# Down projection restructured: seven Strassen-Winograd stages with a new PSUM bank plan, whole-row weight loads, in-place operand sums and a new prefetch loop

A Trainium2 kernel in Tile, reviewed for correctness before it was run.

## The reference

~~~python
import jax, jax.numpy as jnp
from jax import lax
import numpy as np
D_MODEL = 1024
BATCH = 1
SEQ = 128
DEPTH = 1
DEC_BATCH = 1
DEC_SEQ = 512
PAST_LEN = 128
GRID_W = 64
HEAD_DIM = 64
ATTN_DIM = D_MODEL // 2
N_HEADS = ATTN_DIM // HEAD_DIM
N_KV = 2
KV_GROUP = N_HEADS // N_KV
KV_DIM = N_KV * HEAD_DIM
CONV_DIM = D_MODEL - ATTN_DIM
CONV_WIDTH = 3
D_FF = -(-(8 * D_MODEL) // (3 * 256)) * 256
IN_DIM = ATTN_DIM + 2 * KV_DIM + 3 * CONV_DIM
ROT_PAIRS = HEAD_DIM // 4
ROPE_THETA = 10000.0
Q_BLOCK = 128
RMS_EPS = 1e-6
kernel_name = "hymba_diffusion_prefix_step"
def _rms(x, g):
    xf = x.astype(jnp.float32)
    y = xf * lax.rsqrt(jnp.mean(xf * xf, axis=-1, keepdims=True) + RMS_EPS)
    return (y * g.astype(jnp.float32)).astype(x.dtype)
def _axial_rope_tables(n_tokens, dtype):
    rows = n_tokens // GRID_W
    row = jnp.repeat(jnp.arange(rows, dtype=jnp.float32), GRID_W)
    col = jnp.tile(jnp.arange(GRID_W, dtype=jnp.float32), rows)
    inv = 1.0 / (ROPE_THETA ** (jnp.arange(ROT_PAIRS, dtype=jnp.float32) / ROT_PAIRS))
    ang = jnp.stack([row[:, None] * inv, col[:, None] * inv], axis=1)
    return jnp.cos(ang).astype(dtype), jnp.sin(ang).astype(dtype)
def _apply_rope(x, cos, sin):
    b, s, h, _ = x.shape
    xr = x.reshape(b, s, h, 2, 2, ROT_PAIRS)
    x1, x2 = xr[..., 0, :], xr[..., 1, :]
    c = cos[None, :, None]
    sn = sin[None, :, None]
    out = jnp.stack([x1 * c - x2 * sn, x1 * sn + x2 * c], axis=-2)
    return out.reshape(b, s, h, HEAD_DIM)
def _block_attention(q, k, v):
    b, s = q.shape[:2]
    nb = s // Q_BLOCK
    qb = q.reshape(b, nb, Q_BLOCK, N_KV, KV_GROUP, HEAD_DIM).transpose(1, 0, 2, 3, 4, 5)
    scale = HEAD_DIM ** -0.5
    def one_block(qblk):
        sc = jnp.einsum("bqkgd,btkd->bkgqt", qblk, k).astype(jnp.float32) * scale
        p = jax.nn.softmax(sc, axis=-1).astype(v.dtype)
        return jnp.einsum("bkgqt,btkd->bqkgd", p, v)
    out = lax.map(one_block, qb)
    return out.transpose(1, 0, 2, 3, 4, 5).reshape(b, s, ATTN_DIM)
def _short_conv(u, w):
    up = jnp.pad(u, ((0, 0), (1, 1), (0, 0)))
    return w[0] * up[:, :-2] + w[1] * up[:, 1:-1] + w[2] * up[:, 2:]
def _mixer(h, rope, ctx_k, ctx_v, w_in, q_norm, k_norm, conv_w, attn_out_norm, conv_out_norm, w_out):
    b, s, _ = h.shape
    proj = h @ w_in
    q, k, v, gb, gc, u = jnp.split(
        proj, np.cumsum([ATTN_DIM, KV_DIM, KV_DIM, CONV_DIM, CONV_DIM]).tolist(), axis=-1)
    q = _rms(q.reshape(b, s, N_HEADS, HEAD_DIM), q_norm)
    k = _rms(k.reshape(b, s, N_KV, HEAD_DIM), k_norm)
    v = v.reshape(b, s, N_KV, HEAD_DIM)
    if rope is None:
        attn = _block_attention(q, k, v)
    else:
        cos, sin = rope
        q_r = _apply_rope(q, cos, sin)
        k_r = _apply_rope(k, cos, sin)
        k_all = jnp.concatenate([ctx_k, k_r], axis=1)
        v_all = jnp.concatenate([ctx_v, v], axis=1)
        attn = _block_attention(q_r, k_all, v_all)
    y_conv = gb * _short_conv(gc * u, conv_w)
    merged = jnp.concatenate([_rms(attn, attn_out_norm), _rms(y_conv, conv_out_norm)], axis=-1)
    return merged @ w_out, k, v
def _layer(x, cond, rope, ctx_k, ctx_v, norm_mix, norm_ffn, w_ada, b_ada, w_in, q_norm, k_norm,
           conv_w, attn_out_norm, conv_out_norm, w_out, w_gate_up, w_down):
    mod = (jax.nn.silu(cond) @ w_ada + b_ada)[:, None, :]
    sh1, sc1, g1, sh2, sc2, g2 = jnp.split(mod, 6, axis=-1)
    h = _rms(x, norm_mix) * (1 + sc1) + sh1
    mix, k, v = _mixer(h, rope, ctx_k, ctx_v, w_in, q_norm, k_norm, conv_w,
                       attn_out_norm, conv_out_norm, w_out)
    x = x + g1 * mix
    h2 = _rms(x, norm_ffn) * (1 + sc2) + sh2
    gate, up = jnp.split(h2 @ w_gate_up, 2, axis=-1)
    x = x + g2 * ((jax.nn.silu(gate) * up) @ w_down)
    return x, k, v
def setup_inputs(seed: int = 0) -> dict:
    key = jax.random.key(seed)
    ks = jax.random.split(key, 20)
    f = jnp.float32
    nrm = lambda k, shape, s: jax.random.normal(k, shape, f) * s
    return {
        "x_prompt": nrm(ks[0], (BATCH, SEQ, D_MODEL), 1.0),
        "x_sample": nrm(ks[1], (DEC_BATCH, DEC_SEQ, D_MODEL), 1.0),
        "c": nrm(ks[2], (DEC_BATCH, D_MODEL), 1.0),
        "cache_k": nrm(ks[3], (DEC_BATCH, DEPTH, PAST_LEN, N_KV, HEAD_DIM), 1.0),
        "cache_v": nrm(ks[4], (DEC_BATCH, DEPTH, PAST_LEN, N_KV, HEAD_DIM), 1.0),
        "c_ctx": nrm(ks[5], (D_MODEL,), 1.0),
        "norm_mix": 1.0 + nrm(ks[6], (DEPTH, D_MODEL), 0.02),
        "norm_ffn": 1.0 + nrm(ks[7], (DEPTH, D_MODEL), 0.02),
        "w_ada": nrm(ks[8], (DEPTH, D_MODEL, 6 * D_MODEL), 0.5 * D_MODEL ** -0.5),
        "b_ada": nrm(ks[9], (DEPTH, 6 * D_MODEL), 0.02),
        "w_in": nrm(ks[10], (DEPTH, D_MODEL, IN_DIM), D_MODEL ** -0.5),
        "q_norm": 1.0 + nrm(ks[11], (DEPTH, HEAD_DIM), 0.02),
        "k_norm": 1.0 + nrm(ks[12], (DEPTH, HEAD_DIM), 0.02),
        "conv_w": nrm(ks[13], (DEPTH, CONV_WIDTH, CONV_DIM), CONV_WIDTH ** -0.5),
        "attn_out_norm": 1.0 + nrm(ks[14], (DEPTH, ATTN_DIM), 0.02),
        "conv_out_norm": 1.0 + nrm(ks[15], (DEPTH, CONV_DIM), 0.02),
        "w_out": nrm(ks[16], (DEPTH, D_MODEL, D_MODEL), D_MODEL ** -0.5),
        "w_gate_up": nrm(ks[17], (DEPTH, D_MODEL, 2 * D_FF), D_MODEL ** -0.5),
        "w_down": nrm(ks[18], (DEPTH, D_FF, D_MODEL), D_FF ** -0.5),
    }
def reference(x_prompt, x_sample, c, cache_k, cache_v, c_ctx, norm_mix, norm_ffn, w_ada, b_ada,
              w_in, q_norm, k_norm, conv_w, attn_out_norm, conv_out_norm, w_out, w_gate_up, w_down):
    rope = _axial_rope_tables(x_sample.shape[1], x_sample.dtype)
    cond_ctx = c_ctx[None, :]
    xp = x_prompt
    xs = x_sample
    new_k, new_v = [], []
    for l in range(DEPTH):
        params = (norm_mix[l], norm_ffn[l], w_ada[l], b_ada[l], w_in[l], q_norm[l], k_norm[l],
                  conv_w[l], attn_out_norm[l], conv_out_norm[l], w_out[l], w_gate_up[l], w_down[l])
        xp, k_l, v_l = _layer(xp, cond_ctx, None, None, None, *params)
        new_k.append(k_l)
        new_v.append(v_l)
        xs, _, _ = _layer(xs, c, rope, cache_k[:, l], cache_v[:, l], *params)
    ctx_k = jnp.stack(new_k, axis=1)
    ctx_v = jnp.stack(new_v, axis=1)
    return (xp, xs, ctx_k, ctx_v)
_drawn_inputs = setup_inputs
def setup_inputs(seed=0):
    import zlib
    import numpy as np
    out = dict(_drawn_inputs(seed))
    spreads = {}
    factors = {'norm_mix': 2.856,
     'norm_ffn': 8.0,
     'q_norm': 8.0,
     'k_norm': 3.159,
     'attn_out_norm': 8.0,
     'conv_out_norm': 8.0}
    for name, (base, spread) in spreads.items():
        noise = np.random.default_rng([zlib.crc32(name.encode()), seed]).standard_normal(out[name].shape)
        drawn = base * np.exp(spread * noise) if base else spread * noise
        out[name] = __import__('jax').numpy.asarray(drawn.astype(out[name].dtype))
    for name, factor in factors.items():
        out[name] = (out[name] * factor).astype(out[name].dtype)
    return out
~~~

## The kernel before

This version passed the check below.

Parts that the change does not touch are left out, as marked.

~~~python
import itertools
from contextlib import ExitStack
import concourse.bass as bass
import concourse.tile as tile
from concourse import mybir
from concourse.masks import make_identity
from concourse._compat import with_exitstack
F32 = mybir.dt.float32
F32R = mybir.dt.float32r
AF = mybir.ActivationFunctionType
ALU = mybir.AluOpType
AX = mybir.AxisListType
P = 128
D = 1024
KD = D // P
NL = 4
NT = 5
TOK = NT * P
CTX = 4
HD = 64
NH = 8
NKV = 2
GRP = NH // NKV
DFF = 2816
NF = DFF // P
HALF = TOK // 2
NKEY = 640
EPS = 1e-6
CG = 32
SOQ = [0, -300, -300, -300]
P1SEQ = 'm h a 0 1 2 3 4'
P1PRE = ('r0 r1 r2 x0 r3 x1 v0 x2 a0 w0 x3 m0 r4 h00 a1 q02 q01 x4 q00 m1 h01 h10 a2 q03 h11 p0 q04 c0')
XB = 3
XTE = [0, 1, 0, 1, 1, 1, 0, 1, 1, 0]
SEQ = ('k1 c0 q4 k4 C0 k0 K4 Q4 q0 a0 k2 F1 a1 t0 K0 k3 K1 o0 t1 F1 Q0 K2 o1 K3 F1 S0.0 F1 F1 S0.1 F1 q1 '
       'F1 F1 S1.0 F1 T0.0 S1.1 T0.1 F1 T0.2 O0.0 O0.1 S2.0 O0.2 T1.0 F1 T1.1 O1.0 S2.1 T1.2 F1 Q1 F1 '
       'S3.0 F1 r4 O1.1 F1 O1.2 F1 T2.0 F1 T2.1 S3.1 T2.2 F1 q2 F1 O2.0 F1 O2.1 S4.0 O2.2 T3.0 F1 T3.1 '
       'F1 S4.1 O3.0 F1 T3.2 O3.1 F1 S5.0 F1 O3.2 T4.0 F1 T4.1 S5.1 F1 F1 T4.2 O4.0 O4.1 F1 S6.0 O4.2 '
       'T5.0 F1 T5.1 S6.1 F1 O5.0 F1 O5.1 r0 T5.2 F1 F1 Q2 S7.0 O5.2 q3 T6.0 F1 T6.1 F1 O6.0 T6.2 S7.1 '
       'F1 F1 O6.1 S8.0 O6.2 F1 T7.0 F1 F1 S8.1 T7.1 O7.0 F1 F1 T7.2 S9.0 F1 O7.1 F1 O7.2 T8.0 F1 T8.1 '
       'F1 S9.1 O8.0 F1 F1 O8.1 T8.2 F1 T9.0 S10.0 O8.2 F1 T9.1 O9.0 F1 Q3 S10.1 T9.2 O9.1 r1 F1 S11.0 '
       'F1 T10.0 O9.2 F1 F1 S11.1 T10.1 F1 F1 F1 O10.0 S12.0 T10.2 O10.1 T11.0 F1 O10.2 T11.1 F1 S12.1 '
       'T11.2 O11.0 O11.1 F1 O11.2 F1 F1 T12.0 S13.0 F1 T12.1 O12.0 S13.1 F1 T12.2 F1 O12.1 r2 S14.0 '
       'T13.0 F1 F1 O12.2 T13.1 S14.1 F1 F1 O13.0 T13.2 S15.0 O13.1 F1 T14.0 O13.2 S15.1 F1 F1 F1 T14.1 '
       'O14.0 F1 F1 F1 T15.0 O14.1 T14.2 F1 T15.1 F1 F1 F1 O14.2 F1 O15.0 T15.2 F1 O15.1 O15.2')
GB = 6
SOP = [20, 0]
CPP = 50
GSP = 30
GSN = -100
BSE = 60
AOP = 9
NPLAIN = 2
DLA = 5
DTM = 3
DSP = 0
RLA = 8
RLB = 13
G2S = (0, 3)
QEV = '00001'
PPO = ''
RSP = 0
CRP = '0e'
PX = 2
DSI = 0
PT = 2
PRB = 4
PHB = 2
XP = 50
XPL = 400
GSE = 0
TAT = (0, 1)
AWB = 4
AO = 6
SOON = 640
SOW = -850
NA = [0, 1]
QTB = 3
WFB = 3
WHB = 4
AHEAD = 3
OSQ = 2
AFB = 4
LOADS = [0, 0, 0, 0, 2, 1, -1, 0, 3, 3, 2, 2]
O_Q, O_K, O_GB, O_GC, O_U = 0, 512, 768, 1280, 1792
def build(ctx, tc, x_prompt, x_sample, c, cache_k, cache_v, c_ctx, norm_mix, norm_ffn, w_ada, b_ada,
          w_in, q_norm, k_norm, conv_w, attn_out_norm, conv_out_norm, w_out, w_gate_up, w_down,
          rope_c, rope_s, o_prompt, o_sample, o_k, o_v):
    nc = tc.nc
    act, dve, pool, pe, sp = nc.scalar, nc.vector, nc.gpsimd, nc.tensor, nc.sync
    pools = {}
    where = {}
    def open_pool(name, side, names):
        g = tc.tile_pool(name=name, bufs=1, side=side, reuse_waits="tile")
        pools[name] = (g, g.__enter__())
        for n in names.split():
            where[n] = name
    def open_psum(name, bufs):
        g = tc.tile_pool(name=name, bufs=1, space=bass.MemoryType.PSUM, reuse_waits="tile")
        pools["psum"] = (g, g.__enter__())
        pbufs.clear()
        pbufs.update(bufs)
    def close_pool(name):
        pools[name][0].__exit__(None, None, None)
# ... lines 105 to 107 left out
    def T(tag, shape, dt=F32, bufs=1):
        seq[0] += 1
        return pools[where.get(tag, "A")][1].tile(list(shape), dt, tag=tag, bufs=bufs, name=f"{tag}_{seq[0]}")
    def PB(shape=(P, 512), dt=F32, tag="t"):
        seq[0] += 1
        if kept.get(tag):
            w = kept[tag].pop()
            n = 1
            for y in shape[1:]:
                n *= y
            w = w[:, :n] if tag != "s" else w
            if tag != "s" and len(shape) > 2:
                names = "abc"[:len(shape) - 1]
                w = w.rearrange("p (" + " ".join(names) + ") -> p " + " ".join(names), **dict(zip(names, shape[1:])))
            return w
        return pools["psum"][1].tile(list(shape), dt, tag=tag, bufs=pbufs[tag], name=f"p{tag}_{seq[0]}")
    def PS2():
        return PB((P, 2, 512), tag="s")
    def T2(shape, dt=F32):
        return T("t2", shape, dt, 2)
    def f32(ap):
        return ap.bitcast(F32)
    def early(n):
        return tc.high_priority(n)
    def split(hi, lo, src):
        act.activation(hi, src, AF.Copy)
        dve.tensor_tensor(lo, src, f32(hi), ALU.subtract)
    def mm3(out, lh, ll, rh, rl, start, stop, more=False):
        pe.matmul(out, lh, rh, start=start, stop=False, skip_group_check=more)
        pe.matmul(out, lh, rl, start=False, stop=False, skip_group_check=more)
        pe.matmul(out, ll, rh, start=False, stop=stop, skip_group_check=more)
    def rstd_of(ss, n, scale, extra=None, tag="rs"):
        w = ss.shape[1]
        ms = T("ms", (P, w), F32, 4)
        dve.tensor_scalar(ms, ss, scale, EPS, ALU.mult, ALU.add)
        r = T(tag, (P, w), F32, 6)
        pool.tensor_tensor(r, ms, neghalf[:, :w], ALU.pow)
        if extra is not None:
            dve.tensor_scalar_mul(r, r, extra)
        return r
    open_pool("A", "left", "")
    open_pool("F", "right", "of y oz ysum m0 g1 rs5 cp")
    open_pool("H", "right", " ".join(f"hH{k} hL{k}" for k in range(KD)))
    open_pool("B1", "left", "t2 tab selT identr ck cv")
    open_pool("B0", "left", "crow rows rows2 res x xT hF af")
    open_psum("pp1", {"t": 2, "c": 2, "s": 2})
    x_dram = [x_sample[0, t * P:(t + 1) * P, :] for t in range(NL)] + [x_prompt[0]]
# ... lines 155 to 158 left out
    wg = w_gate_up[0].rearrange("(k p) n -> p k n", p=P)
    wd = w_down[0].rearrange("(k p) n -> p k n", p=P)
    order, place, stream_at, phase = [], {}, [0], [0]
    def plan(key, src, ph=0, ring="w", gain=None):
        place[key] = len(order)
        order.append([key, src, ph, ring, gain, None])
    ops = [0]
    def op_load(e):
        f, name = e[0][1:]
        g, u = (order[place[x, f]][5] for x in "gu")
        a11, a12, a21, a22 = g[:, 0:4], g[:, 4:8], u[:, 0:4], u[:, 4:8]
        if name[0] == "S":
            if name == "S1":
                sums[f] = T("sx", (P, 2, 4, P), F32, 2)
            s13, s24 = sums[f][:, 0], sums[f][:, 1]
            src, x, y, op = {"S1": (s13, a21, a22, ALU.add), "S2": (s24, s13, a11, ALU.subtract),
                             "S3": (s13, a11, a21, ALU.subtract), "S4": (s24, a12, s24, ALU.subtract)}[name]
            with early(SOP[f >= NPLAIN]):
                dve.tensor_tensor(src, x, y, op)
        else:
            src = {"A11": a11, "A12": a12, "A21": a21, "A22": a22}[name]
        w = T(("wh", "wl")[ops[0] % 2], (P, 2, 4, P), F32R, WHB)
        ops[0] += 1
        with early(SOP[f >= NPLAIN]):
            split(w[:, 0], w[:, 1], src)
        e[5] = w
    sums = {}
    def load(e, later=False):
        key, src, ph, ring, gain, _ = e
        if ring == "op":
            op_load(e)
            return
        a, b = src.shape[1], src.shape[2]
        wf = T("aw", (P, a, b), F32, AWB) if ring == "a" else T("wf", (P, a, b), F32, WFB)
        sp.dma_start(wf, src)
        if ring in "af":
            e[5] = wf
            return
        if later:
            deferred.append((e, wf))
            return
        load_split(e, wf)
    deferred = []
    in_pre = [False]
    def load_split(e, wf):
        key, src, ph, ring, gain, _ = e
        a, b = src.shape[1], src.shape[2]
        wh = T(ring + "h", (P, a, b), F32R, WHB)
        wl = T(ring + "l", (P, a, b), F32R, WHB)
        if gain is None:
            with early(SOQ[key[1]] if key[0] == 'q' else SOW):
                split(wh, wl, wf)
        else:
            for i in range(a):
                g = vec[:, gain + i:gain + i + 1]
                act.activation(wh[:, i], wf[:, i], AF.Copy, scale=g)
                dve.scalar_tensor_tensor(wl[:, i], wf[:, i], g, f32(wh[:, i]), ALU.mult, ALU.subtract)
        e[5] = (wh, wl)
    def load_next(later=False):
        load(order[stream_at[0]], later)
        stream_at[0] += 1
    def W(key):
        p = place[key]
        while not in_pre[0] and stream_at[0] < len(order):
            nxt = order[stream_at[0]][0][0]
            ahead = AO if nxt == "o" else AOP if nxt in ("g", "u", "op") else AHEAD
            if stream_at[0] > p + ahead or order[stream_at[0]][2] > phase[0]:
                break
            load_next()
        assert order[p][5] is not None, key
        return order[p][5]
    V_MIX, V_FFN, V_AON, V_CON, V_CW = 48, 56, 64, 68, 72
    ADA = [(2, 0), (2, 1), (3, 0), (3, 1), (4, 0), (4, 1)]
    CONV = [(off, ct) for ct in range(4) for off in (O_GC, O_U, O_GB)]
# ... lines 233 to 236 left out
    ada_steps = [(sec, j, h) for sec, j in ADA for h in range(4)]
    for n, (off, ct) in enumerate(CONV + [(None, 0)]):
        if off is not None:
            plan(("conv", off, ct), wi[:, :, off + ct * P:off + (ct + 1) * P])
        for sec, j, h in ada_steps[2 * n:2 * n + 2 if off is not None else None]:
            col = sec * D + j * 512
            plan(("ada", sec, j, h), wa[:, 2 * h:2 * h + 2, col:col + 512], 1, "a")
    for j in range(2):
        for kp in range(4):
            plan(("o", j, kp), wo[:, 2 * kp:2 * kp + 2, j * 512:(j + 1) * 512], 2 * j, "w", V_AON + 2 * kp)
    PLAIN, PRODS = ("A11", "A12", "A21", "A22"), ("A11", "S1", "S2", "A12", "S3", "S4", "A22")
    def plan_raw(f, x, ph=3):
        col = f * P + (DFF if x == "u" else 0)
        plan((x, f), wg[:, :, col:col + P], ph, "f")
    def plan_ops(f, names, ph=3):
        for x in names:
# ... lines 253 to 258 left out
    crow = T("crow", (16, P))
    sp.dma_start(crow[0:8, :], c[0].rearrange("(r q) -> r q", q=P))
    sp.dma_start(crow[8:16, :], c_ctx.rearrange("(r q) -> r q", q=P))
    def ada1_load(k):
        out = []
        for h in range(2):
            wf = T("af", (P, 4, 2, P), F32, AFB)
            for i, col in enumerate((D + k * P, k * P)):
                sp.dma_start(wf[:, :, i], wa[:, 4 * h:4 * h + 4, col:col + P])
            out.append(wf)
            yield
        ada1[k] = out
# ... lines 271 to 285 left out
    def x_load():
        xt = T("x", (P, D), F32, NT)
        sp.dma_start(xt, x_dram[len(xs)])
        xs.append(xt)
    def ada1_next(n):
        for _ in range(n):
            next(loads, None)
    for a in LOADS:
        if a > 0:
            ada1_next(a)
        elif a < 0:
            load_next(True)
        else:
            x_load()
# ... lines 300 to 309 left out
    sel = T("sel", (P, CG))
    dve.tensor_reduce(sel, ident.rearrange("p (g c) -> p c g", c=CG), AX.X, ALU.add)
    selT = T("selT", (P, 2, P), F32R)
    def cond_mm(out, k, w):
        g = k % 4
        pe.matmul(out[CG * g:CG * (g + 1)], cp[:, k], w, start=(k < 4), stop=(k >= KD - 4), skip_group_check=True)
    vec = T("vec", (P, 84))
    nb = T("nb", (P, 2, KD))
# ... lines 318 to 507 left out
    KA = T("KA", (P, NKV, 768), F32R)
    KB = T("KB", (P, NKV, 768), F32R)
    VS = T("VS", (P, 6, NKV, 2, HD), F32R)
# ... lines 511 to 555 left out
    PADW = 644
    yf = T("y", (P, 4, PADW - 2))
    ysum = T("ysum", (P, PADW - 2))
    CH = [(0, 384), (384, 256)]
    PIECES = [(0, slice(0, 384), slice(0, 384), slice(1, 385)),
# ... lines 561 to 654 left out
    NFILL = 12 * 6 + 12
# ... lines 656 to 689 left out
    GRPS = [(0, 1), (2, 3), (4,)]
# ... lines 691 to 764 left out
    def ctx_o(v):
# ... lines 766 to 770 left out
        act.activation(e, ov, AF.Copy)
        att_add(CTX, v, e)
    def att_rms(t):
        sps = PB((P, 1))
# ... lines 775 to 784 left out
    def rms_of(t):
        if t == CTX or t >= 0:
            att_rms(t)
    steps = {"k": lambda t: ks.update({t: kv_mm(t)}), "K": lambda t: k_turn(ks.pop(t), 0 if t == CTX else t + 2),
             "q": lambda t: qs.update({t: q_split(t)}), "Q": lambda t: qT.__setitem__(t, q_turn(qs.pop(t))),
             "F": F, "c": lambda t: k_first(), "C": lambda t: k_turn(ks.pop("c"), 1),
             "a": ctx_s, "t": ctx_t, "o": ctx_o, "r": att_rms}
    for x in SEQ.split():
        if "." in x:
            n, i = (int(y) for y in x[1:].split("."))
            {"S": att_s, "T": att_t, "O": att_o}[x[0]](units[n], i)
        else:
            steps[x[0]](int(x[1:]))
    F(1000)
    close_pool("B2")
# ... lines 800 to 803 left out
    for x in PPO:
        for _ in range(1):
            kept[x] = [PS2() if x == "s" else PB(tag=x)]
    open_pool("X", "left", "x2 x2n g2 sx")
    open_pool("GT", "left", "gT")
    open_pool("Y1", "left", "B11 B21")
    open_pool("D", "right", "mix mH mL")
    phase[0] = 2
    if DSI:
        act.activation(warm, warm, AF.Silu)
    h2 = [T("gT", (P, 4, TOK), F32, 3) for _ in range(2)]
    LO, HI = slice(0, HALF), slice(HALF, TOK)
    FPOS = [(t + 1) * P for t in range(NL)] + [0]
    x2 = [None] * NT
    x2n = {}
    TORD = [[CTX] + list(range(NL))] * 2
    def h2_turn(t):
        cc = 1 if t == CTX else 0
        for g in range(2):
            tp = PB((P, 4, P))
            for i in range(4):
                k = 4 * g + i
                pe.transpose(tp[:, i], x2n[t][:, k * P:(k + 1) * P], ident)
            for i in range(4):
                k = 4 * g + i
                with early(XPL):
                    act.activation(h2[g][:, i, FPOS[t]:FPOS[t] + P], tp[:, i], AF.Identity,
                                   bias=modB[1][:, k, cc:cc + 1], scale=modA[1][:, k, cc:cc + 1])
    def mix_half(src):
        mh = T("mH", (P, 4, P), F32R, 4)
        ml = T("mL", (P, 4, P), F32R, 4)
        split(mh, ml, src)
        return mh, ml
    g2 = [T("g2", (P, D), F32, 2) for _ in range(2)]
    B, Bsrc = {}, {}
    B, Bsrc = {}, {}
    def b_tile(name):
        w = T("gT", (P, 2, 4, HALF), F32R, 3) if name == "B12" else T(name, (P, 2, 4, HALF), F32R)
        Bsrc[name] = w
        B[name] = [(w[:, 0, i], w[:, 1, i]) for i in range(4)]
    def b_split(name, src, c0, c1):
        if name not in B:
            b_tile(name)
        w = Bsrc[name][:, :, :, c0:c1]
        with early(BSE):
            split(w[:, 0], w[:, 1], src)
    def b_lo(c0, c1):
        for x in range(2):
            b_split(f"B{x + 1}1", h2[x][:, :, c0:c1], c0, c1)
    def b_hi(c0, c1):
        for x in range(2):
            b_split(f"B{x + 1}2", h2[x][:, :, HALF + c0:HALF + c1], c0, c1)
    def b_sums():
        ta, tb = (T("cu", (P, 4, HALF), F32, 3) for _ in range(2))
        b11, b21, b12, b22 = (h2[x][:, :, y] for y in (LO, HI) for x in range(2))
        for name, out, x, y in (("T1", ta, b12, b11), ("T2", ta, b22, ta), ("T3", tb, b22, b12), ("T4", ta, b21, ta)):
            dve.tensor_tensor(out, x, y, ALU.subtract)
            b_split(name, out, 0, HALF)
    for j in range(2):
        cols = slice(j * 512, (j + 1) * 512)
        for n, t in enumerate(TORD[j]):
            cc = 1 if t == CTX else 0
            c0 = t * P + (2 if t == CTX else 0)
            ms = [mix_ctx if t == CTX else mix_half(of[t]), mix_half(yf[:, :, c0:c0 + P])]
            ab = PS2()
            for half in range(2):
                for p in range(4):
                    wh, wl = W(("o", j, 2 * half + p // 2))
                    mm3(ab[:, half], ms[half][0][:, p], ms[half][1][:, p], wh[:, p % 2], wl[:, p % 2],
                        p == 0, p == 3)
                    if j == 1 and n >= 2 and (half, p) == TAT:
                        h2_turn(TORD[1][n - 2])
                        if n == 3:
                            b_lo(0, 256)
                        if n == 4:
                            with early(XPL):
                                b_lo(256, HALF)
                if j == 0 and CRP == f"{n}{'me'[half]}":
                    next(ada_gen, None)
                    conv_rms()
            if j == 0 and n == 1:
                att_rms(NL - 1)
            if j == 0:
                x2[t] = T("x2", (P, D), F32, NT)
                sp.dma_start(x2[t], x_dram[t])
            with early(XP if j == 0 else XPL):
                m = T("mix", (P, 512), F32, 2)
                act.activation(m, ab[:, 1], AF.Copy, scale=rB[t])
                dve.scalar_tensor_tensor(m, ab[:, 0], rA[t], m, ALU.mult, ALU.add)
                e = pool if j == 0 and n < PX else dve
                e.tensor_tensor(m, m, g1[cc][:, cols], ALU.mult)
                e.tensor_tensor(x2[t][:, cols], m, x2[t][:, cols], ALU.add)
            if j == 1:
                with early(XPL):
                    x2n[t] = T("x2n", (P, D), F32, 2)
                    ss = T("ss", (P, 1), F32, 6)
                    act.activation(x2n[t], x2[t], AF.Square, accum_out=ss)
                    r = rstd_of(ss, 1, 1.0 / D)
                    dve.tensor_scalar_mul(x2n[t], x2[t], r)
    close_pool("psum")
    open_psum("pp4", {"f": 6, "t": 2})
    close_pool("D")
    close_pool("F")
    open_pool("Y2", "left", "B22 T1 T2 T3 T4")
    open_pool("G", "right", "cg cu u2 p5 sg")
    for x in ("T1", "T2", "T3", "B22", "T4"):
        b_tile(x)
    st, pair, gdram, late = {}, [None, None], [], []
    gd_pool = tc.tile_pool(name="gd", bufs=1, space=bass.MemoryType.DRAM)
    gd = gd_pool.__enter__()
    def FB():
        return PB((P, 512), tag="f")
    def prod(out, f, a, b, start=True, stop=True, more=False):
        w = W(("op", f, a))
        for k in range(4):
            mm3(out[:, :HALF], w[:, 0, k], w[:, 1, k], *B[b][k], start and k == 0, stop and k == 3, more)
    def plain(f, bs, toks, between=None):
        ps = [FB(), FB()]
        for x, a in zip(ps, ("A1", "A2")):
            for i in (1, 2):
                prod(x, f, f"{a}{i}", bs[i - 1], i == 1, i == 2)
                if between and (a, i) == between[0]:
                    between[1]()
        if toks is LO:
# ... lines 928 to 938 left out
    def ff_out(f, cu):
        if f % 2 == 0:
            pair[1] = T("gT", (P, 2048), F32R, 3), cu
            g = pair[1][0][:, 0:768].rearrange("p (a t) -> p a t", a=2)
            src = cu[:, 0:384]
        else:
            g = pair[1][0][:, 768:2048].rearrange("p (a t) -> p a t", a=2)
            src = cu
        with early(GSP if f >= NPLAIN else GSN):
            split(g[:, 0], g[:, 1], src)
        if f % 2 == 0:
            return
        g, ca = pair[1]
        c_lo, c_hi = slice(P, 3 * P), slice(3 * P, TOK)
        s4, g4 = T("sg", (P, 4, 256)), T("gT", (P, 4, 2, 256), F32R, 3)
        with early(GSP if f >= NPLAIN else GSN):
            dve.tensor_tensor(s4[:, 0], ca[:, c_hi], cu[:, c_hi], ALU.add)
            dve.tensor_tensor(s4[:, 2], ca[:, c_lo], ca[:, c_hi], ALU.subtract)
            dve.tensor_tensor(s4[:, 1], s4[:, 0], ca[:, c_lo], ALU.subtract)
            dve.tensor_tensor(s4[:, 3], cu[:, c_lo], s4[:, 1], ALU.subtract)
            split(g4[:, :, 0], g4[:, :, 1], s4)
        d = gd.tile([P, 4096], F32, tag=f"gd{f // 2}", name=f"gd_{f // 2}")
        gdram.append(d)
        def store():
            sp.dma_start(d[:, 0:2048], f32(g))
            sp.dma_start(d[:, 2048:4096], f32(g4.rearrange("p a b t -> p (a b t)")))
        if f == NF - 1:
            late.append(store)
        else:
            store()
    def copy_of(tag, ps):
        x = T(tag, (P, HALF))
        with early(CPP):
            act.activation(x, ps[:, :HALF], AF.Copy)
        return x
    def preload(ps):
        x = FB()
        with early(CPP):
            act.activation(x[:, :HALF], ps[:, :HALF], AF.Copy)
        return x
    def ff_a(f):
        b1 = FB()
        prod(b1, f, "A11", "B11")
        st[f] = [b1, preload(b1), None, None, None]
    def ff_c(f):
        st[f][2] = FB()
        prod(st[f][2], f, "S1", "T1")
        st[f][4] = copy_of("p5", st[f][2])
    def ff_d(f):
        prod(st[f][0], f, "S2", "T2", start=False, more=True)
        st[f][3] = copy_of("u2", st[f][0])
    def ff_e(f):
        b1, b2, b3, u2, p5 = st[f]
        prod(b2, f, "A12", "B21", start=False, more=True)
        cg, cu = T("cg", (P, TOK), F32, 2), cu_of(f)
        act.activation(cg[:, LO], b2[:, :HALF], AF.Silu)
        prod(b1, f, "S3", "T3", start=False, more=True)
        b4 = preload(b1)
        dve.tensor_tensor(cu[:, HI], b1[:, :HALF], p5, ALU.add)
        prod(b3, f, "S4", "B22", start=False, more=True)
        prod(b4, f, "A22", "T4", start=False, more=True)
        dve.tensor_tensor(cu[:, LO], b4[:, :HALF], cg[:, LO], ALU.mult)
        st[f] = cg, cu, b3, u2
    def ff_end(f):
        cg, cu, b3, u2 = st.pop(f)
        dve.tensor_tensor(cg[:, HI], b3[:, :HALF], u2, ALU.add)
        act.activation(cg[:, HI], cg[:, HI], AF.Silu)
        dve.tensor_tensor(cu[:, HI], cu[:, HI], cg[:, HI], ALU.mult)
        ff_out(f, cu)
    for f in range(NF):
        if f == 0:
            plain(0, ("B11", "B21"), LO, (("A1", 2), lambda: h2_turn(TORD[1][-2])))
            b_hi(0, 192)
            phase[0] = 3
            plain(1, ("B11", "B21"), LO, (("A1", 1), lambda: h2_turn(TORD[1][-1])))
            b_hi(192, HALF)
            b_sums()
            for x in range(NPLAIN):
                plain(x, ("B12", "B22"), HI)
        elif f >= NPLAIN:
            ff_a(f)
            ff_c(f)
            if f - 1 in st:
                ff_end(f - 1)
            ff_d(f)
            ff_e(f)
    ff_end(NF - 1)
    for n in ("G", "Y2", "Y1", "GT"):
        close_pool(n)
    open_pool("DG", "left", "tt q dm bb pad")
    open_pool("DR", "left", "r11 r12 r22 r21")
    NPR = NF // 2
    LATE, RIGHT = slice(0, 512), slice(512, D)
    raws, tsum, asrc = {}, {}, [0]
    def raw(q, p):
        if (q, p) not in raws:
            f, c = 2 * p + int(q[0]) - 1, (int(q[1]) - 1) * 512
            raws[q, p] = T("r" + q, (P, 512), F32, NPR)
            sp.dma_start(raws[q, p], wd[:, f, c:c + 512])
        return raws[q, p]
    def a_read(p, where_):
        tag = "wf" if asrc[0] % 5 < 3 else "sx"
        asrc[0] += 1
        d = gdram[p]
        if where_[0] == "S":
            i = int(where_[1]) - 1
            a = T(tag, (P, 2, 256), F32R, 3 if tag == "wf" else 2)
            sp.dma_start(f32(a), d[:, 2048 + 512 * i:2560 + 512 * i].rearrange("p (a t) -> p a t", a=2))
            return a
        base, w, c0, c1 = {"11": (0, 384, 0, 384), "1c": (0, 384, 0, 128), "12": (768, 640, 0, 384), "22": (768, 640, 384, 640)}[where_]
        a = T(tag, (P, 2, c1 - c0), F32R, 3 if tag == "wf" else 2)
        sp.dma_start(f32(a), d[:, base:base + 2 * w].rearrange("p (a t) -> p a t", a=2)[:, :, c0:c1])
        return a
    def sum_of(name, p):
        if name in ("T3", "T2"):
            if name == "T3":
                tsum[p] = T("tt", (P, 512), F32, NPR)
                dve.tensor_tensor(tsum[p], raw("22", p), raw("12", p), ALU.subtract)
            else:
                dve.tensor_tensor(tsum[p], tsum[p], raw("11", p), ALU.add)
            return tsum[p]
        x, y = (raw("12", p), raw("11", p)) if name == "T1" else (raw("21", p), tsum[p])
        dve.tensor_tensor(y, x, y, ALU.subtract)
        return y
    def b_op(name, p):
        src = raw(name[1:], p) if name[0] == "B" else sum_of(name, p)
        w = T(("wh", "wl")[ops[0] % 2], (P, 2, 512), F32R, WHB)
        ops[0] += 1
        split(w[:, 0], w[:, 1], src)
        return w
    sp_order = tc.manual_schedule(engines={mybir.EngineType.SP})
    sp_order.__enter__()
    STAGES = [("B11", "11"), ("B12", "1c"), ("T3", "S3"), ("B21", "12"), ("T2", "S2"), ("T1", "S1"), ("T4", "22"), ("B22", "S4")]
    dsteps = [(i, p) for i in range(len(STAGES)) for p in range(NPR)]
    made, gone = {}, [0]
    raw_order = [(x, p) for x in ("11", "12", "22", "21") for p in range(NPR)]
    def get(n):
        while raw_order and 4 * NPR - len(raw_order) < RLA + n * RLB // 10:
            raw(*raw_order.pop(0))
        for k in range(n, min(gone[0] + DLA, len(dsteps))):
            if k not in made:
                i, p = dsteps[k]
                with early(DSP):
                    a = a_read(p, STAGES[i][1])
                    c = None
                    if i == len(STAGES) - 1:
                        c = T("r11", (P, 2, P), F32R, NPR)
                        sp.dma_start(f32(c), gdram[p][:, 768:2048].rearrange("p (a t) -> p a t", a=2)[:, :, 0:P])
                    made[k] = a, b_op(STAGES[i][0], p), c
        if late:
            late.pop()()
        return made[n]
    def dmm(ps, l, r, first, last, c0=0, n=512):
        for a, (x, y) in enumerate(((0, 0), (0, 1), (1, 0))):
            for c in range(0, n, 256):
                pe.matmul(ps[:, c:c + 256], l[:, x], r[:, y, c0 + c:c0 + c + 256], start=first and a == 0 and c == 0,
                          stop=last and a == 2, skip_group_check=True)
    def g2_step(j, kp):
        w = T("x2n", (P, 2, 512), F32, 2)
        col = 5 * D + j * 512
        sp.dma_start(w, wa[:, 2 * kp:2 * kp + 2, col:col + 512])
        if kp == 0:
            g2acc[0] = T("bb", (P, 2, 512))
        for i in range(2):
            k = 2 * kp + i
            for cc in range(2):
                g = g2acc[0][:, cc]
                if k == 0:
                    dve.tensor_scalar_mul(g, w[:, i], cs[:, k, cc:cc + 1])
                else:
                    dve.scalar_tensor_tensor(g, w[:, i], cs[:, k, cc:cc + 1], g, ALU.mult, ALU.add)
    def g2_out(j):
        cols = slice(j * 512, (j + 1) * 512)
        bb = T("x2n", (P, 512), F32, 2)
        sp.dma_start(bb, b_ada[0, 5 * D + j * 512:5 * D + (j + 1) * 512].partition_broadcast(P))
        for cc in range(2):
            ps = PB()
            pe.matmul(ps, ones, g2acc[0][:, cc], start=True, stop=True)
            dve.tensor_tensor(g2[cc][:, cols], ps, bb, ALU.add)
    g2acc = [None]
    def settle(t, cols, ps, extra=None):
        n = cols.stop - cols.start
        cc = 1 if t == CTX else 0
        dm = T("dm", (P, 512), F32, 2)[:, :n]
        if extra is not None:
            dve.tensor_tensor(dm, ps, extra, ALU.add)
            ps = dm
        dve.tensor_tensor(dm, ps, g2[cc][:, cols], ALU.mult)
        dve.tensor_tensor(x2[t][:, cols], dm, x2[t][:, cols], ALU.add)
        sp.dma_start(o_dram[t][:, cols], x2[t][:, cols])
    X, Q, CX = [FB(), FB()], [FB(), FB()], [FB(), FB()]
    q7 = T("q", (P, 2, 512))
    def stage(i, jobs, end=None):
        cut = NPR - DTM
        for p in range(cut):
            a, b, c = get(i * NPR + p)
            for ps, fn, first, last, done in jobs:
                dmm(ps, fn(a, c), b, first and p == 0, False)
            gone[0] += 1
            if i in G2S and p % 2 == 0:
                g2_step(G2S.index(i), p // 2)
        if i in G2S:
            g2_out(G2S.index(i))
        tail = [get(i * NPR + p) for p in range(cut, NPR)]
        for n, (ps, fn, first, last, done) in enumerate(jobs):
            halves = ((0, 512),) if not (end and n == len(jobs) - 1) else ((0, 256), (256, 256))
            for c0, w in halves:
                for p, (a, b, c) in enumerate(tail):
                    dmm(ps[:, c0:], fn(a, c), b, False, last and p == DTM - 1, c0, w)
                if done:
                    done(c0, w)
        gone[0] += DTM
    def tok(n, base=0):
        return lambda a, c: a[:, :, base + n * P:base + (n + 1) * P]
    def copy(dst, src):
        with early(CPP):
            act.activation(dst, src, AF.Copy)
    def to(t, ps, col, extra=None):
        return lambda c0, w: settle(t, slice(col + c0, col + c0 + w), ps[:, c0:c0 + w], extra)
    stage(0, [(X[n], tok(n, P), True, True, None) for n in range(2)] + [(CX[0], tok(0), True, False, None)])
    stage(1, [(CX[1], tok(0), True, False, None)])
    stage(2, [(Q[n], tok(n), True, True, lambda c0, w, n=n: (copy(q7[:, n], Q[n]), copy(Q[n], X[n]))) for n in range(2)])
    stage(3, [(CX[0], tok(0), False, True, to(CTX, CX[0], 0))] + [(Q[n], tok(n, P), False, True, to(n, Q[n], 0)) for n in range(2)])
    stage(4, [(X[n], tok(n), False, True, lambda c0, w, n=n: copy(Q[n], X[n])) for n in range(2)])
    stage(5, [(Q[n], tok(n), False, True, to(2 + n, Q[n], 512, q7[:, n])) for n in range(2)])
    stage(6, [(X[n], tok(n), False, True, to(2 + n, X[n], 0, q7[:, n])) for n in range(2)])
    stage(7, [(CX[1], lambda a, c: c, False, True, to(CTX, CX[1], 512))] + [(Q[n], tok(n), False, True, to(n, Q[n], 512)) for n in range(2)], True)
    sp_order.__exit__(None, None, None)
    pe_order.__exit__(None, None, None)
    for n in ("psum", "DR", "DG", "X", "A"):
        close_pool(n)
    gd_pool.__exit__(None, None, None)
tile_hymba = with_exitstack(build)
_INS = ["x_prompt", "x_sample", "c", "cache_k", "cache_v", "c_ctx", "norm_mix", "norm_ffn", "w_ada", "b_ada",
        "w_in", "q_norm", "k_norm", "conv_w", "attn_out_norm", "conv_out_norm", "w_out", "w_gate_up", "w_down"]
_OUTS = [((1, 128, 1024), "float32"), ((1, 512, 1024), "float32"),
         ((1, 1, 128, 2, 64), "float32"), ((1, 1, 128, 2, 64), "float32")]
def _rope_constants():
    import numpy as np
    tok = np.arange(512)
    inv = (1.0 / (np.float32(10000.0) ** (np.arange(16, dtype=np.float32) / np.float32(16)))).astype(np.float32)
    cos = np.zeros((512, 2, 2, 16), np.float32)
    sin = np.zeros((512, 2, 2, 16), np.float32)
    for a, pos in enumerate((tok // 64, tok % 64)):
        ang = pos.astype(np.float32)[:, None] * inv
        cos[:, a, 0] = cos[:, a, 1] = np.cos(ang)
        sin[:, a, 0] = -np.sin(ang)
        sin[:, a, 1] = np.sin(ang)
    return cos.reshape(512, 64), sin.reshape(512, 64)
def kernel(**inputs):
    import numpy as _np
    import concourse.bacc as _bacc
    import concourse.tile as _tile
    from concourse import mybir as _mybir
    from concourse.bass_utils import run_bass_kernel_spmd as _run
    nc = _bacc.Bacc("TRN2", target_bir_lowering=False, num_devices=1, dynamic_dma_scratch_size=4096)
    arrays, args = {}, []
    for name in _INS:
        arrays[f"in_{name}_dram"] = _np.ascontiguousarray(inputs[name])
    cos, sin = _rope_constants()
    arrays["rope_c_dram"] = cos
    arrays["rope_s_dram"] = sin
    for name, a in arrays.items():
        args.append(nc.dram_tensor(name, a.shape, _mybir.dt.from_np(a.dtype), kind="ExternalInput").ap())
    for i, (shape, dtype) in enumerate(_OUTS):
        dt = _mybir.dt.from_np(_np.dtype(dtype))
        args.append(nc.dram_tensor(f"out_{i}_dram", shape, dt, kind="ExternalOutput").ap())
    with _tile.TileContext(nc) as tc:
        tile_hymba(tc, *args)
    r = _run(nc, [arrays], core_ids=[0])
    return tuple(r.results[0][f"out_{i}_dram"] for i in range(len(_OUTS)))
~~~

## The change

The down projection is reordered from eight stages to seven. The A11 block is read once and multiplied by both B11 and B12, and the Winograd products accumulate in place in PSUM, with partial results kept in SBUF (`cp1`, `cp5`, `cu2`) for the final sums. Weight rows are loaded into full-width `fa`/`fb` tiles, and T1, T2, T3 and T4 are formed in place over the raw halves, which removes the separate `tt` buffers. A single `ahead()` routine prefetches activations through eight rotating slots in `wf`, `sx` and `ad`, and limits the split weight operands to the `wh`/`wl` slots. The g2 steps and outputs are spread over the stages at listed points.

~~~diff
--- before.py
+++ after.py
@@ -50,14 +50,14 @@
 GSN = -100
 BSE = 60
 AOP = 9
 NPLAIN = 2
-DLA = 5
 DTM = 3
-DSP = 0
-RLA = 8
+AD = 3
+RLA = 4
 RLB = 13
-G2S = (0, 3)
+G2S = [(0, 2), (0, 5), (0, 8), (1, 2), (3, 1), (3, 4), (3, 7), (3, 10)]
+G2O = [(2, 2), (4, 4)]
 QEV = '00001'
 PPO = ''
 RSP = 0
 CRP = '0e'
@@ -1024,77 +1024,61 @@
             ff_e(f)
     ff_end(NF - 1)
     for n in ("G", "Y2", "Y1", "GT"):
         close_pool(n)
-    open_pool("DG", "left", "tt q dm bb pad")
-    open_pool("DR", "left", "r11 r12 r22 r21")
+    open_pool("DG", "left", "cp1 cp5 cu2 dm bb ad")
+    open_pool("DR", "left", "fa fb")
     NPR = NF // 2
-    LATE, RIGHT = slice(0, 512), slice(512, D)
-    raws, tsum, asrc = {}, {}, [0]
+    raws, asrc, ops2 = {}, [0], [0]
     def raw(q, p):
-        if (q, p) not in raws:
-            f, c = 2 * p + int(q[0]) - 1, (int(q[1]) - 1) * 512
-            raws[q, p] = T("r" + q, (P, 512), F32, NPR)
-            sp.dma_start(raws[q, p], wd[:, f, c:c + 512])
-        return raws[q, p]
-    def a_read(p, where_):
-        tag = "wf" if asrc[0] % 5 < 3 else "sx"
+        x = q[0]
+        if (x, p) not in raws:
+            raws[x, p] = T("f" + "ab"[int(x) - 1], (P, D), F32, NPR)
+            if x == "1":
+                sp.dma_start(raws[x, p], wd[:, 2 * p])
+        if x == "2" and (q, p) not in raws:
+            raws[q, p] = None
+            c = (int(q[1]) - 1) * 512
+            sp.dma_start(raws[x, p][:, c:c + 512], wd[:, 2 * p + 1, c:c + 512])
+        c = (int(q[1]) - 1) * 512
+        return raws[x, p][:, c:c + 512]
+    SRC = [("wf", 3), ("sx", 2), ("ad", AD)]
+    SEQ_A = [t for t, n in SRC for _ in range(n)]
+    def a_read(p, name):
+        tag = SEQ_A[asrc[0] % len(SEQ_A)]
         asrc[0] += 1
         d = gdram[p]
-        if where_[0] == "S":
-            i = int(where_[1]) - 1
-            a = T(tag, (P, 2, 256), F32R, 3 if tag == "wf" else 2)
-            sp.dma_start(f32(a), d[:, 2048 + 512 * i:2560 + 512 * i].rearrange("p (a t) -> p a t", a=2))
-            return a
-        base, w, c0, c1 = {"11": (0, 384, 0, 384), "1c": (0, 384, 0, 128), "12": (768, 640, 0, 384), "22": (768, 640, 384, 640)}[where_]
-        a = T(tag, (P, 2, c1 - c0), F32R, 3 if tag == "wf" else 2)
-        sp.dma_start(f32(a), d[:, base:base + 2 * w].rearrange("p (a t) -> p a t", a=2)[:, :, c0:c1])
+        if name[0] == "S":
+            i = int(name[1]) - 1
+            src = d[:, 2048 + 512 * i:2560 + 512 * i].rearrange("p (a t) -> p a t", a=2)
+        else:
+            base, w, c0, c1 = {"11": (0, 384, 0, 384), "12": (768, 640, 0, 384), "22": (768, 640, 384, 640)}[name]
+            src = d[:, base:base + 2 * w].rearrange("p (a t) -> p a t", a=2)[:, :, c0:c1]
+        a = T(tag, (P, 2, src.shape[2]), F32R, dict(SRC)[tag])
+        sp.dma_start(f32(a), src)
         return a
-    def sum_of(name, p):
-        if name in ("T3", "T2"):
-            if name == "T3":
-                tsum[p] = T("tt", (P, 512), F32, NPR)
-                dve.tensor_tensor(tsum[p], raw("22", p), raw("12", p), ALU.subtract)
-            else:
-                dve.tensor_tensor(tsum[p], tsum[p], raw("11", p), ALU.add)
-            return tsum[p]
-        x, y = (raw("12", p), raw("11", p)) if name == "T1" else (raw("21", p), tsum[p])
+    def ctx_read(p):
+        c = T("x2n", (P, 2, P), F32R, 2)
+        sp.dma_start(f32(c), gdram[p][:, 768:2048].rearrange("p (a t) -> p a t", a=2)[:, :, 0:P])
+        return c
+    def b_sum(name, p):
+        x, y = {"T1": ("12", "11"), "T2": ("22", "11"), "T3": ("22", "12"), "T4": ("21", "11")}[name]
+        x, y = raw(x, p), raw(y, p)
         dve.tensor_tensor(y, x, y, ALU.subtract)
-        return y
     def b_op(name, p):
-        src = raw(name[1:], p) if name[0] == "B" else sum_of(name, p)
-        w = T(("wh", "wl")[ops[0] % 2], (P, 2, 512), F32R, WHB)
-        ops[0] += 1
+        src = raw(name[1:] if name[0] == "B" else "12" if name == "T3" else "11", p)
+        w = T(("wh", "wl")[ops2[0] % 2], (P, 2, 512), F32R, WHB)
+        ops2[0] += 1
         split(w[:, 0], w[:, 1], src)
         return w
-    sp_order = tc.manual_schedule(engines={mybir.EngineType.SP})
-    sp_order.__enter__()
-    STAGES = [("B11", "11"), ("B12", "1c"), ("T3", "S3"), ("B21", "12"), ("T2", "S2"), ("T1", "S1"), ("T4", "22"), ("B22", "S4")]
-    dsteps = [(i, p) for i in range(len(STAGES)) for p in range(NPR)]
-    made, gone = {}, [0]
-    raw_order = [(x, p) for x in ("11", "12", "22", "21") for p in range(NPR)]
-    def get(n):
-        while raw_order and 4 * NPR - len(raw_order) < RLA + n * RLB // 10:
-            raw(*raw_order.pop(0))
-        for k in range(n, min(gone[0] + DLA, len(dsteps))):
-            if k not in made:
-                i, p = dsteps[k]
-                with early(DSP):
-                    a = a_read(p, STAGES[i][1])
-                    c = None
-                    if i == len(STAGES) - 1:
-                        c = T("r11", (P, 2, P), F32R, NPR)
-                        sp.dma_start(f32(c), gdram[p][:, 768:2048].rearrange("p (a t) -> p a t", a=2)[:, :, 0:P])
-                    made[k] = a, b_op(STAGES[i][0], p), c
-        if late:
-            late.pop()()
-        return made[n]
     def dmm(ps, l, r, first, last, c0=0, n=512):
         for a, (x, y) in enumerate(((0, 0), (0, 1), (1, 0))):
             for c in range(0, n, 256):
                 pe.matmul(ps[:, c:c + 256], l[:, x], r[:, y, c0 + c:c0 + c + 256], start=first and a == 0 and c == 0,
                           stop=last and a == 2, skip_group_check=True)
-    def g2_step(j, kp):
+    g2acc = [None]
+    def g2_step(n):
+        j, kp = n // 4, n % 4
         w = T("x2n", (P, 2, 512), F32, 2)
         col = 5 * D + j * 512
         sp.dma_start(w, wa[:, 2 * kp:2 * kp + 2, col:col + 512])
         if kp == 0:
@@ -1114,56 +1098,104 @@
         for cc in range(2):
             ps = PB()
             pe.matmul(ps, ones, g2acc[0][:, cc], start=True, stop=True)
             dve.tensor_tensor(g2[cc][:, cols], ps, bb, ALU.add)
-    g2acc = [None]
-    def settle(t, cols, ps, extra=None):
-        n = cols.stop - cols.start
+    def settle(t, c0, ps, extra=None):
+        n = ps.shape[1]
         cc = 1 if t == CTX else 0
+        cols = slice(c0, c0 + n)
         dm = T("dm", (P, 512), F32, 2)[:, :n]
         if extra is not None:
             dve.tensor_tensor(dm, ps, extra, ALU.add)
             ps = dm
         dve.tensor_tensor(dm, ps, g2[cc][:, cols], ALU.mult)
         dve.tensor_tensor(x2[t][:, cols], dm, x2[t][:, cols], ALU.add)
         sp.dma_start(o_dram[t][:, cols], x2[t][:, cols])
-    X, Q, CX = [FB(), FB()], [FB(), FB()], [FB(), FB()]
-    q7 = T("q", (P, 2, 512))
-    def stage(i, jobs, end=None):
-        cut = NPR - DTM
+    def keep(tag, pss):
+        c = T(tag, (P, 2, 512))
+        for n in range(2):
+            with early(CPP):
+                act.activation(c[:, n], pss[n], AF.Copy)
+        return c
+    X, V, CX = [FB(), FB()], [FB(), FB()], [FB(), FB()]
+    Y = []
+    def tok(n):
+        return lambda a, c: a[:, :, n * P:(n + 1) * P]
+    STAGES = [("11", ("B11", "B12"), [(X, 0, tok(1), 0, 1, 1), (X, 1, tok(2), 0, 1, 1), (CX, 0, tok(0), 0, 1, 0), (CX, 1, tok(0), 1, 1, 0)]),
+              ("S1", ("T1",), [(V, 0, tok(0), 0, 1, 0), (V, 1, tok(1), 0, 1, 0)]),
+              ("S2", ("T2",), [(X, 0, tok(0), 0, 0, 1), (X, 1, tok(1), 0, 0, 1)]),
+              ("12", ("B21",), [(Y, 0, tok(1), 0, 1, 1), (Y, 1, tok(2), 0, 1, 1), (CX, 0, tok(0), 0, 0, 1)]),
+              ("S3", ("T3",), [(X, 0, tok(0), 0, 0, 1), (X, 1, tok(1), 0, 0, 1)]),
+              ("S4", ("B22",), [(V, 0, tok(0), 0, 0, 1), (V, 1, tok(1), 0, 0, 1), (CX, 1, lambda a, c: c, 0, 0, 1)]),
+              ("22", ("T4",), [(X, 0, tok(0), 0, 0, 1), (X, 1, tok(1), 0, 0, 1)])]
+    dsteps = [(i, p) for i in range(len(STAGES)) for p in range(NPR)]
+    raw_order = [("11", p) for p in range(NPR)] + [("22", p) for p in range(NPR)] + [("21", p) for p in range(NPR)]
+    made, gone, mops, rused, g2n = {}, [0], [0], [0], [0]
+    def ahead():
+        while raw_order and rused[0] < RLA + gone[0] * RLB // 10:
+            raw(*raw_order.pop(0))
+            rused[0] += 1
+        k = len(made)
+        while k < len(dsteps) and k < gone[0] + len(SEQ_A):
+            i, p = dsteps[k]
+            n = len(STAGES[i][1])
+            if mops[0] - sum(len(STAGES[dsteps[m][0]][1]) for m in range(gone[0])) + n > 2 * WHB - 1:
+                break
+            c = ctx_read(p) if i == 5 else None
+            made[k] = [a_read(p, STAGES[i][0]), [], c]
+            for x in STAGES[i][1]:
+                made[k][1].append(b_op(x, p))
+            for at, name in SUMS:
+                if at == i:
+                    b_sum(name, p)
+            mops[0] += n
+            k += 1
+            if late:
+                late.pop()()
+    SUMS = [(0, "T1"), (1, "T2"), (3, "T3"), (2, "T4")]
+    sp_order = tc.manual_schedule(engines={mybir.EngineType.SP})
+    sp_order.__enter__()
+    for i, (_, _, jobs) in enumerate(STAGES):
+        if i == 3:
+            Y.extend((FB(), FB()))
+        last = i == len(STAGES) - 1
+        cut = NPR - DTM if last else NPR
         for p in range(cut):
-            a, b, c = get(i * NPR + p)
-            for ps, fn, first, last, done in jobs:
-                dmm(ps, fn(a, c), b, first and p == 0, False)
+            ahead()
+            a, bs, c = made[i * NPR + p]
+            for bank, n, fn, o, first, fin in jobs:
+                dmm(bank[n], fn(a, c), bs[o], bool(first) and p == 0, bool(fin) and p == NPR - 1)
             gone[0] += 1
-            if i in G2S and p % 2 == 0:
-                g2_step(G2S.index(i), p // 2)
-        if i in G2S:
-            g2_out(G2S.index(i))
-        tail = [get(i * NPR + p) for p in range(cut, NPR)]
-        for n, (ps, fn, first, last, done) in enumerate(jobs):
-            halves = ((0, 512),) if not (end and n == len(jobs) - 1) else ((0, 256), (256, 256))
-            for c0, w in halves:
-                for p, (a, b, c) in enumerate(tail):
-                    dmm(ps[:, c0:], fn(a, c), b, False, last and p == DTM - 1, c0, w)
-                if done:
-                    done(c0, w)
-        gone[0] += DTM
-    def tok(n, base=0):
-        return lambda a, c: a[:, :, base + n * P:base + (n + 1) * P]
-    def copy(dst, src):
-        with early(CPP):
-            act.activation(dst, src, AF.Copy)
-    def to(t, ps, col, extra=None):
-        return lambda c0, w: settle(t, slice(col + c0, col + c0 + w), ps[:, c0:c0 + w], extra)
-    stage(0, [(X[n], tok(n, P), True, True, None) for n in range(2)] + [(CX[0], tok(0), True, False, None)])
-    stage(1, [(CX[1], tok(0), True, False, None)])
-    stage(2, [(Q[n], tok(n), True, True, lambda c0, w, n=n: (copy(q7[:, n], Q[n]), copy(Q[n], X[n]))) for n in range(2)])
-    stage(3, [(CX[0], tok(0), False, True, to(CTX, CX[0], 0))] + [(Q[n], tok(n, P), False, True, to(n, Q[n], 0)) for n in range(2)])
-    stage(4, [(X[n], tok(n), False, True, lambda c0, w, n=n: copy(Q[n], X[n])) for n in range(2)])
-    stage(5, [(Q[n], tok(n), False, True, to(2 + n, Q[n], 512, q7[:, n])) for n in range(2)])
-    stage(6, [(X[n], tok(n), False, True, to(2 + n, X[n], 0, q7[:, n])) for n in range(2)])
-    stage(7, [(CX[1], lambda a, c: c, False, True, to(CTX, CX[1], 512))] + [(Q[n], tok(n), False, True, to(n, Q[n], 512)) for n in range(2)], True)
+            if g2n[0] < 8 and (i, p) in G2S:
+                g2_step(g2n[0])
+                g2n[0] += 1
+            if (i, p) in G2O:
+                g2_out(G2O.index((i, p)))
+        if i == 0:
+            p1 = keep("cp1", X)
+        elif i == 1:
+            p5 = keep("cp5", V)
+        elif i == 2:
+            u2 = keep("cu2", X)
+        elif i == 3:
+            settle(CTX, 0, CX[0])
+            for n in range(2):
+                settle(n, 0, Y[n], p1[:, n])
+        elif i == 4:
+            for n in range(2):
+                settle(2 + n, 512, X[n], p5[:, n])
+        elif i == 5:
+            for n in range(2):
+                settle(n, 512, V[n], u2[:, n])
+            settle(CTX, 512, CX[1])
+        else:
+            ahead()
+            for bank, n, fn, o, first, fin in jobs:
+                for c0, w in ((0, 512),) if n == 0 else ((0, 256), (256, 256)):
+                    for p in range(cut, NPR):
+                        a, bs, c = made[i * NPR + p]
+                        dmm(bank[n][:, c0:], fn(a, c), bs[o], False, p == NPR - 1, c0, w)
+                    settle(2 + n, c0, bank[n][:, c0:c0 + w])
     sp_order.__exit__(None, None, None)
     pe_order.__exit__(None, None, None)
     for n in ("psum", "DR", "DG", "X", "A"):
         close_pool(n)
~~~

## The check

The check is the build for the chip, then a run in the instruction-level simulator with its race detector on. The run must end, and the outputs must be finite and agree with the reference within bounds. The ways it can end:

A. it passes
B. a data race: two accesses to the same memory (SBUF, PSUM or DRAM) that nothing orders, a PSUM bank conflict among them
C. a semaphore race: a wait that different increments can meet, or an increment or clear that is not ordered with a wait and can change what the wait sees
D. deadlock or hang: instructions wait on each other for ever, whether the build finds the cycle, the simulator stops, or the run times out
E. NaN or inf turns up in an output or on the way
F. wrong values: finite, but they differ from the reference by more than the check allows
G. a read of memory that was never written or still holds another tile's data, or an access out of bounds
H. the build refuses the kernel: no space, an operand or instruction that the hardware rules do not allow, or a check of the builder such as low-precision accumulation
I. the chip stops the program with an error

## The review, before the run

**Algebra.**
- The in-place sums run T1 = B12−B11 over `11` (stage 0), T2 = B22−T1 (stage 1) and T4 = B21−T2 (stage 2). T3 = B22−B12 goes over `12` (stage 3).
- Each is emitted after the split that reads the old value and before the stage that needs the new one.
- X holds P1, then U2, U3 and U3+P4. V holds P5, then P5+P3. `p1`, `p5` and `u2` are added in the right settles.
- Context columns: CX[0] sums stages 0 and 3; CX[1] sums stages 0 and 5 with `ctx_read`. All correct.

**Activation slots.** `SEQ_A` has 3+2+3 = 8 entries and `k < gone[0] + len(SEQ_A)`. Step k+8 is therefore created only after step k's matmuls are emitted. Safe.

**Split operands.** At most `2 * WHB - 1` = 7 operands are outstanding, against 8 alternating `wh`/`wl` slots. Safe. After 74 steps the final `ahead()` covers all 77.

**g2.** Four steps precede `(2, 2)`, and the first use of g2 columns 0–511 is the settle after stage 3. The other four precede `(4, 4)`, and the first use of columns 512–1023 is after stage 4. Safe.

**SBUF space.**
- New DG: 3×4096 + 4096 + 4096 + 3×3072 = 29696 bytes. DR: 22×4096 bytes.
- The old layout needed about 34 KiB + 88 KiB, so the new one fits.
- DR now begins slightly below the end of the three old `gT` slots (30720 bytes). The first four `fa` loads precede the `late` store in the manual SP order. The overlap is the last 1024 bytes of the third slot, and the 8192-byte `g`/`g4` tiles do not reach that part. This is a lesser doubt, and it would also be a cycle if tracking went by slot.

**DRAM.** The `late` store is emitted after step 0 is made and before step 10 reads `gdram[10]`. Ordered.

**PSUM, the place that deserves the least trust.** The pool is unchanged: `open_psum("pp4", {"f": 6, "t": 2})`. The Trainium skill, "PSUM — Partial Sum Buffer", gives eight 2 KiB banks per partition. Each `FB()` tile of 512 fp32 fills one bank, so tag `f` has six tiles and there is no spare bank.

`X, V, CX = [FB(), FB()], [FB(), FB()], [FB(), FB()]` takes all six. At stage 3 comes `Y.extend((FB(), FB()))`, two more tiles of the same tag. Live ranges:

- X[0], X[1]: written from stage 0, used again in stages 2, 4 and 6.
- V[0], V[1]: written in stage 1, used again in stage 5. `keep("cp5", V)` copies them but does not end their life.
- CX[0]: stage 0, then stage 3, then `settle(CTX, 0, CX[0])`.
- CX[1]: stage 0, then stage 5.
- Y[0], Y[1]: stage 3.

Stage 3 therefore needs 8 `f` slots and has 6. The old code used only X, Q and CX, with Q copied and refilled, so it stayed at six.

Y[0] needs its slot at its first matmul, stage 3 with p = 0. The earliest release of any `f` tile is CX[0]'s, after its eleventh stage-3 step and its settle. `pe_order` is still open, and in stage 3's job list Y[0] precedes CX[0]. PE cannot reach the releasing matmuls, and Y[0] cannot start until they finish.

Reordering PE would not help. CX[0] would need all eleven stage-3 A tiles while Y still holds the first ones, and only eight A slots exist.

No `kept` entry rescues `FB()` in the visible code, since `PPO` is empty. The two `t` banks belong to another tag and serve `g2_out`.

**Second doubt.** V is read by `keep` after stage 1 with `fin` = 0, so no matmul has carried `stop`. The same skill page allows a synchronised read of a partial sum within a group. The build would not get that far.

Chances: A 3%, B 1%, C 0.5%, D 91%, E 0.5%, F 1%, G 1%, H 2%, I 0%.

Forecast: D

## The result

The version deadlocked.

~~~text
DeadlockException: Deadlock detected!
  line 1238, in kernel: with _tile.TileContext(nc) as tc:
~~~

## The repair

A later version passed the same check. Against the failing version:

~~~diff
--- before.py
+++ after.py
@@ -46,19 +46,19 @@
 GB = 6
 SOP = [20, 0]
 CPP = 50
 GSP = 30
 GSN = -100
 BSE = 60
 AOP = 9
 NPLAIN = 2
 DTM = 3
-AD = 3
+AD = 4
 RLA = 4
 RLB = 13
 G2S = [(0, 2), (0, 5), (0, 8), (1, 2), (3, 1), (3, 4), (3, 7), (3, 10)]
 G2O = [(2, 2), (4, 4)]
 QEV = '00001'
 PPO = ''
 RSP = 0
 CRP = '0e'
 PX = 2
@@ -1150,19 +1150,19 @@
             mops[0] += n
             k += 1
             if late:
                 late.pop()()
     SUMS = [(0, "T1"), (1, "T2"), (3, "T3"), (2, "T4")]
     sp_order = tc.manual_schedule(engines={mybir.EngineType.SP})
     sp_order.__enter__()
     for i, (_, _, jobs) in enumerate(STAGES):
         if i == 3:
-            Y.extend((FB(), FB()))
+            Y.extend((PB(), PB()))
         last = i == len(STAGES) - 1
         cut = NPR - DTM if last else NPR
         for p in range(cut):
             ahead()
             a, bs, c = made[i * NPR + p]
             for bank, n, fn, o, first, fin in jobs:
                 dmm(bank[n], fn(a, c), bs[o], bool(first) and p == 0, bool(fin) and p == NPR - 1)
             gone[0] += 1
             if g2n[0] < 8 and (i, p) in G2S:
~~~

## Which parts matter

Each of these was run through the same check:

- only the part of the repair at lines 55 to 55 (from `AD = 3`) of the failing version: deadlocked ("DeadlockException: Deadlock detected! / Tile wh_1448_7935 (needed by I-7936, InstActivation from kernel.py::133) is waiting for a slot of tag 'wh' of pool 'A' (bufs=4); all of that tag's slots are held by wh_1427_7767, wh_1431_7803, wh_1435_7839, wh_1442_7880. / Tile pf_1439_7876 (needed by I-7884, InstMatmult from kernel.py::1076) is waiting for a slot of tag 'f' of pool 'pp4' (bufs=6); all of that tag's slots are held by pf_1311_6974, pf_1312_6975, pf_1313_6976, pf_1314_6977, pf_1315_6978, pf_1316_6979.")
- only the part of the repair at lines 1159 to 1159 (from `Y.extend((FB(), FB()))`) of the failing version: deadlocked, as before

## Why

Two parts of the change each deadlock the build, and the repair has one line for each.

**The PSUM tag `f`.** `open_psum("pp4", {"f": 6, "t": 2})` gives tag `f` six slots. `X, V, CX = [FB(), FB()], [FB(), FB()], [FB(), FB()]` takes all six. At stage 3, `Y.extend((FB(), FB()))` asks for two more.

None of the six is free by then. X is used until stage 6, V and `CX[1]` until stage 5, and `CX[0]` until `settle(CTX, 0, CX[0])` after stage 3.

In code order the six holders come first, then `Y[0]`. The matmuls that finish `CX[0]` come after the first matmul into `Y[0]`: every step of stage 3 runs the Y jobs, and `CX[0]` finishes only at the eleventh step. PE waits at `Y[0]` for a slot that only its own later matmuls can free.

The run with only `AD = 4` shows this cycle, and its numbers can be counted:
- `pf_1311` to `pf_1316` are six consecutive names, as the single X, V, CX line creates them. `pf_1439` is `Y[0]`.
- By stage 3 the raw loads are all emitted, so a new step takes two names, one for its A tile and one for its split operand.
- The split of step (3,5) is 1437, `cu2` is 1438, Y is 1439 and 1440, and step (3,6) has `wh_1442`.
- Counting back, `wh_1435`, `wh_1431` and `wh_1427` belong to steps (3,4), (3,2) and (3,0).
- Counting on, step (3,7) takes 1443 and 1444. The `g2_step` at (3,1) takes 1445 and 1446. Step (3,8) then takes 1447 and `wh_1448`.

The holder `wh_1427` precedes the waiter `wh_1448` in code. Its slot is freed by the matmuls of step (3,0), the very step whose `Y[0]` matmul is stuck. The `wh` line of the message is therefore a consequence.

`Y.extend((PB(), PB()))` moves Y to tag `t`, whose two slots are free at that time. `g2_out` uses them at (2,2) and again at (4,4), on either side of Y's life. This is a cure.

**The `AD` line.** With only the Y line repaired the build still deadlocks, so a second cycle exists. That run prints no slot detail, so the following is an inference.

The A slot count does not explain it. The `2 * WHB - 1` limit stops `ahead()` at seven outstanding steps, and `AD = 3` already gives eight slots.

What `AD` does change is where `DR` starts. `DG` holds 29696 bytes with `AD = 3` and 32768 with `AD = 4`. The closed `GT` pool at the same base had three slots of 10240 bytes, 30720 in all. With `AD = 3`, `DR` begins 1024 bytes before the end of the third `gT` slot. The old `DG` was 34816 bytes, so the old `DR` began clear of it.

In code order, the last pair's `gT` tiles are the holders and the first `fa` load is the waiter. The `late` store, which releases the holders, is third. SP runs in manual order, with four `fa` loads before the `late` store. If the first `fa` tile waits for a slot that the last pair holds, SP waits for its own later instruction.

`AD = 4` removes the overlap. That would be a real cure, but it rests on a 2048-byte margin which no line states.

**Not settled.** The evidence does not show which cycle the failing version met first; by code order the `DR` one comes earlier. It also does not show which slot the last pair occupied, or whether the wait covers a whole slot. The 8192-byte tiles end below 29696. Moving the `late` store ahead of the first `raw` loads would test this explanation; not run.

## On a chip

The build stops before a program exists, so nothing reaches a chip. The Y shortage is of `f` slots: the Trainium skill, "PSUM — Partial Sum Buffer", gives eight 2 KiB banks, the code's six `f` and two `t` tiles fill them, and the two `t` slots are free at stage 3. For the `AD` part the code shows only an order in which SP would wait for itself if the first `fa` tile had to wait for the last pair's slot, and no run shows what a chip would do with it.

## The review in hindsight

The letter was right, and so was one of the two causes. The deciding step was the live-range list that ended in "Stage 3 therefore needs 8 `f` slots and has 6." It went on to note that `Y[0]` precedes `CX[0]` in the job list and that PE is in manual order. The run with only `AD = 4` prints exactly those six holders and that waiter.

If the layout inference holds, the flaw is in ranking. The review computed that `DR` starts inside the third `gT` slot and that four `fa` loads precede the `late` store. It then set this aside as "a lesser doubt" because "the 8192-byte `g`/`g4` tiles do not reach that part". That assumed the wait follows a tile's bytes and not its slot. The review did add that it would be a cycle "if tracking went by slot".

The run with only the Y line repaired shows that a second deadlock was there, and the layout is the best explanation the code offers. Comparing with the old 34816-byte `DG`, which kept `DR` clear of `GT`, would have shown that the change introduced this overlap and given it more weight.

## What to carry to other kernels

When a change adds accumulators to a PSUM tag, list every tile of that tag with its last reader, and compare the peak with `bufs` at the point where the new tile is first written. A copy to SBUF does not end a tile's life if the tile is accumulated into again later. When a change resizes a pool that replaces a closed one, recompute where the next pool starts. Check whether any load there precedes, on an engine in manual order, the store that frees the old contents. After finding one deadlock, keep looking: here each half of the repair alone still deadlocked.
